# Two-layer HGRN and GLA stack with gated convolutional FFNs

A Trainium2 kernel in raw Bass, and a series of changes to it. Each change is traced through the code, then its result is given.

The kernel runs an HGRN layer and a GLA layer, each followed by an FFN, over 1152 tokens held as nine tiles of 128 in `tm`. SP streams weight units into the ten `ring_raw` slots, and Pool (with ACT for four units of each output projection) splits them into `ring_hi` and `ring_lo`. PE forms products from three matmuls (`mm3`) in the eight PSUM banks, and ACT and DVE evacuate the banks and do the elementwise work. Residual sums and layer norms run on `tm`, and their `ln_*` semaphores count on through four rounds of nine tiles. Every engine has its own instruction block, and explicit semaphore counts order one engine's data against another's.

## The inputs

The reference program's inputs, by name, type and shape:

~~~text
x_prompt: float32 [1, 1024, 1024]
x_sample: float32 [8, 16, 1024]
state_hgrn: float32 [1, 8, 8, 128, 128]
state_gla: float32 [1, 8, 4, 128, 256]
state_ffn_conv: float32 [2, 8, 2, 2816]
lb_param: float32 [3, 1024]
hgrn_w_in: float32 [1, 1024, 4096]
hgrn_w_out: float32 [1, 1024, 1024]
hgrn_norm_g: float32 [1, 128]
gla_w_in: float32 [1, 1024, 3088]
gla_w_gk2: float32 [1, 16, 512]
gla_b_gk2: float32 [1, 512]
gla_w_out: float32 [1, 1024, 1024]
gla_norm_g: float32 [1, 256]
ln_mix_g: float32 [2, 1024]
ln_mix_b: float32 [2, 1024]
ffn_w_up: float32 [2, 1024, 5632]
ffn_conv_w: float32 [2, 3, 2816]
ffn_conv_b: float32 [2, 2816]
ffn_w_down: float32 [2, 2816, 1024]
ln_ffn_g: float32 [2, 1024]
ln_ffn_b: float32 [2, 1024]
~~~

## The kernel

This version passes the check below. Parts that the changes do not touch are left out, as marked.

~~~python
import concourse.bass as bass
from concourse import mybir
from contextlib import ExitStack
P = 128
D = 1024
KD = D // P
PROMPT, STREAMS, STREAM_T = 1024, 8, 16
T = PROMPT + STREAMS * STREAM_T
NT = T // P
PT = PROMPT // P
CH = 384
NC = T // CH
TPC = CH // P
FF = 2816
NFF = FF // P
GROUPS = NFF // 2
DOWN_ALL = (GROUPS - 1) * 2 * NT + 1
W_SLOTS = [4, 5, 2, 3, 6, 7, 8, 9]
DOWN_SLOTS, DOWN_SLOTS_LAST = (4, 5), (1, 2)
R_SLOT = 3
SLOTS = 10
O_AHEAD = [[2, 3], []] + [[_t + 2] for _t in range(2, NT - 2)] + [[], []]
W_ORDER = [("o", 0), ("o", 1)]
# ... lines 24 to 26 left out
HEADS_H, HEADS_G = 8, 4
DV_H, DV_G = 128, 256
RANK = 16
ALPHA = 4.0 ** 0.25
LN_EPS, RMS_EPS = 1e-5, 1e-6
LEVELS = [64, 32, 16, 8, 4, 2, 1]
NL = len(LEVELS)
DEC_FROM = LEVELS.index(STREAM_T // 2)
UNIT = 1024
ROWS = 2 * STREAMS + 4
TAILS = 2 + 2 * STREAMS
JOB_O = (2 * NT, 8 * NT)
JOB_G = 6 * NT
U_H = 0
U_WH = U_H + 4 * HEADS_H
U_F0 = U_WH + 8
U_R = U_F0 + 6 * GROUPS
U_G = U_R + 1
U_WG = U_G + 6 * HEADS_G
U_F1 = U_WG + 8
def w_job(layer, kind, t):
    return JOB_O[layer] + 2 * W_ORDER.index((kind, t))
class Signal:
    def __init__(self, sem, per, base=0):
        self.sem, self.per, self.base = sem, per, base
    def at(self, i, k):
        return i * self.per + (self.base + k)
    def layer(self, n, passes):
        return Signal(self.sem, self.per, n * self.per * passes)
def build(nc, A, out):
    F32, F32R, U8 = mybir.dt.float32, mybir.dt.float32r, mybir.dt.uint8
    ALU, ACT = mybir.AluOpType, mybir.ActivationFunctionType
    AX = mybir.AxisListType
    with ExitStack() as ctx:
        ctx.enter_context(nc.allow_non_contiguous_dma(reason="small parameters"))
        cursor = [1152]
        def place(name, shape, dt, offset=None):
            size = (4 if dt != U8 else 1)
            for s in shape[1:]:
                size *= s
            size = -(-size // 32) * 32
            if offset is None:
                offset = cursor[0]
                cursor[0] += size
            return nc.alloc_sbuf_tensor_at(name, shape, dt, offset=offset)
# ... lines 72 to 75 left out
        ones = place("ones", [P, 1], F32)
        eps_ln = place("eps_ln", [P, 1], F32)
        eps_rms = place("eps_rms", [P, 1], F32)
        stats = place("stats", [P, 2, 2, 6], F32)
        moments = place("moments", [P, NT, 2], F32)
        std = place("std", [P, NT], F32)
        inv_std = place("inv_std", [P, NT], F32)
        xt_hi = place("xt_hi", [P, KD, T], F32R)
        xt_lo_at = cursor[0]
        xt_lo = place("xt_lo", [P, KD, T], F32R)
        tm = place("tm", [P, NT, D], F32)
        ring_hi, ring_lo, ring_raw = [], [], []
        for s in range(SLOTS):
# ... lines 89 to 153 left out
        bank = [ctx.enter_context(nc.psum_tensor(f"bank{i}", [P, 512], F32)) for i in range(8)]
        x2_dram = nc.dram_tensor("x2_scratch", (T, D), F32, kind="Internal").ap()
        def sem(name):
            return ctx.enter_context(nc.semaphore(name))
# ... lines 158 to 165 left out
        tj_hi = sem("tj_hi")
        tj_lo = sem("tj_lo")
        w_done = sem("w_done")
        w_added = sem("w_added")
        ln_moments = sem("ln_moments")
        ln_sqrt = sem("ln_sqrt")
        ln_std = sem("ln_std")
        ln_step = sem("ln_step")
        ln_a = sem("ln_apply")
        ln_done = sem("ln_done")
        res_io = [sem(f"res_io{t}") for t in range(NT)]
        y_out = sem("y_out")
        lnrow_in = sem("lnrow_in")
# ... lines 179 to 198 left out
        SIG = {"h": {k: Signal(sem(f"att_{k}"), v) for k, v in attention_signals("h", DV_H).items()}, "g": {}}
# ... lines 200 to 202 left out
        def ffn_signals():
            s = dict(a_pe=3, a_out=3, conv=3, gelu=1, b_pe=3, mult=3, h_hi=1, h_lo=1, prev=1, tail=2)
            sig = {k: Signal(sem(f"f_{k}"), v) for k, v in s.items()}
            sig["down"] = Signal(sem("f_down"), 2 * NT)
            sig["added"] = Signal(sem("f_added"), 2 * NT)
            return sig
        FSIG = ffn_signals()
        def ffn_sums(layer):
            return (Signal(FSIG["down"].sem, 2 * NT, layer * DOWN_ALL + 1),
                    Signal(FSIG["added"].sem, 2 * NT, layer * (DOWN_ALL - 1 + NT) + NT))
# ... lines 213 to 217 left out
        def blocks(tile, m, n_tokens):
            return tile[:, 0:n_tokens].rearrange("p (g w) -> p g w", w=2 * m)
        def level_tokens(level):
            return T if level >= DEC_FROM else PROMPT
        SECOND_BANKS = (5, 3, 4)
        MERGED = [("level", 0), ("vg", 0), ("vg", 1)]
# ... lines 224 to 226 left out
        def vg_dst(dv, t):
            return bank[6 + t % 2][:, 0:2 * dv]
        def scores(x, t):
            if t == PT:
                return bank[4 + x % 2][:, 0:P]
            return bank[2 * (x % 2) + t // 4][:, (t % 4) * P:(t % 4 + 1) * P]
        def preds_after(x):
            return 2 * (x + 1) + max(0, x - DEC_FROM + 1)
        KIND = {
# ... lines 236 to 242 left out
        WR = 3 * D
        def slot_count(kind, i, s):
            if kind == "h":
                per = 16 if s < 2 else 32
                return i * per + per
            base = slot_base["g"][s]
            per = 16 if s < 2 else 32
            return i * per + (base + per)
# ... lines 251 to 259 left out
        def ffn_uses():
            for slot in range(6):
                used[slot] += GROUPS - (slot in DOWN_SLOTS)
            for slot in DOWN_SLOTS_LAST:
                used[slot] += 1
# ... lines 265 to 272 left out
            used[slot] += 1
        slot_base["f1"] = list(used)
        block = ctx.enter_context(nc.Block())
        @block.sync
        def _(sp):
            sp.dma_start(ident[:], A["c_ident"]).then_inc(ident_in, 16)
            def first_unit(slot, col):
                sp.dma_start(ring_raw[slot][:, :].rearrange("p (k n) -> p k n", k=KD),
                             A["hgrn_w_in"][0][:, col:col + P].rearrange("(k p) n -> p k n", p=P)).then_inc(slot_in[slot], 16)
            first_unit(0, D)
            for t in range(NT):
                src = A["x_prompt"][0, t * P:(t + 1) * P, :] if t < PT else A["x_sample"].rearrange("b s d -> (b s) d")
                sp.dma_start(tm[:, t, :], src).then_inc(x_in[t], 16)
                if t == TPC - 1:
                    first_unit(1, 0)
            for dst, src in ((level_f32, A["c_level"]), (keep_f32, A["c_keep"]),
                             (own_stream, A["c_stream"]),
                             (att["h"]["norm"], A["hgrn_norm_g"][0].partition_broadcast(P))):
                sp.dma_start(dst[:], src).then_inc(const_in, 16)
            for r in range(3):
                sp.dma_start(att["h"]["lb"][:, :, r], A["lb_param"][r].rearrange("(h p) -> p h", p=P)).then_inc(const_in, 16)
            def attention(K, i, first):
                S, w, dv, tile = SIG[K["n"]], K["w"], K["dv"], att[K["n"]]
                if not first:
                    sp.wait_ge(S["q_proj"].sem, S["q_proj"].at(i - 1, 3))
                    sp.wait_ge(S["k_proj"].sem, S["k_proj"].at(i - 1, 3))
                for s, x in () if first else ((0, K["first"]), (1, K["second"])):
                    sp.dma_start(ring_raw[s][:, :].rearrange("p (k n) -> p k n", k=KD),
                                 w[:, bass.ds(i * P + K[x + "c"], P)].rearrange("(k p) n -> p k n", p=P)).then_inc(slot_in[s], 16)
                kk = UNIT // (2 * dv)
                if first and K["n"] == "g":
                    sp.wait_ge(S["r_pe"].sem, 3)
                for u in range(KD // kk):
                    if not first and u == 0:
                        sp.wait_ge(S["vg_pe"].sem, S["vg_pe"].at(i - 1, S["vg_pe"].per))
                    for part, col in ((0, K["vc"]), (1, K["gc"])):
                        dst = ring_raw[2 + u][:, :].rearrange("p (k n) -> p k n", k=kk)[:, :, part * dv:(part + 1) * dv]
                        src = w[u * kk * P:(u + 1) * kk * P, bass.ds(i * dv + col, dv)].rearrange("(k p) n -> p k n", p=P)
                        sp.dma_start(dst, src).then_inc(slot_in[2 + u], 16)
                if K["n"] == "g" and not first:
                    sp.wait_ge(S["z_proj"].sem, S["z_proj"].at(i - 1, 3))
                    sp.dma_start(tile["wgk"][:, :], A["gla_w_gk2"][0][:, bass.ds(i * P, P)]).then_inc(S["wgk_in"].sem, 16)
                if not first:
                    attention_out(K, i - 1)
                    sp.wait_ge(S["stream_out"].sem, S["stream_out"].at(i - 1, 16))
                sp.dma_start(tile["s0"][:, :, :], K["state_in"][:, bass.ds(i, 1), :, :].rearrange("b o k v -> k (b o) v")
                             ).then_inc(S["s0_in"].sem, 16)
            def attention_out(K, i):
                S, tile = SIG[K["n"]], att[K["n"]]
                sp.wait_ge(S["chain"].sem, S["chain"].at(i, PT))
                sp.dma_start(K["state_out"][bass.ds(i, 1), :, :].rearrange("o k v -> k (o v)"),
                             tile["chain"][:, PT - 1, :]).then_inc(S["state_out"].sem, 16)
                sp.wait_ge(S["s0new"].sem, S["s0new"].at(i, STREAMS))
                sp.dma_start(K["stream_out"][:, bass.ds(i, 1), :, :].rearrange("b o k v -> k (b o) v"),
                             tile["s0"][:, :, :]).then_inc(S["stream_out"].sem, 16)
            def out_unit(w, u):
                half, kp = u // 4, u % 4
                sp.dma_start(ring_raw[W_SLOTS[u]][:, :].rearrange("p (k n) -> p k n", k=2),
                             w[kp * 2 * P:(kp + 1) * 2 * P, half * 512:(half + 1) * 512].rearrange("(k p) n -> p k n", p=P)
                             ).then_inc(slot_in[W_SLOTS[u]], 16)
            def out_units(K, w):
                S, heads = SIG[K["n"]], K["heads"]
                for u in range(4):
                    if u == (2 if K["n"] == "h" else 0):
                        sp.wait_ge(S["vg_pe"].sem, S["vg_pe"].at(heads - 1, NT))
                    out_unit(w, u)
                attention_out(K, heads - 1)
                sp.wait_ge(S["o_pe"].sem, S["o_pe"].at(heads, 0))
                for u in range(4, 7):
                    out_unit(w, u)
                sp.wait_ge(S["final"].sem, S["final"].at(heads, 0))
                out_unit(w, 7)
            def residual_in(layer, src):
                for t in range(NT):
                    sp.wait_ge(tj_done, w_job(layer, "o", t) + 2)
                    sp.dma_start(tm[:, t, :], src(t)).then_inc(res_io[t], 16)
            def before_ffn(K, layer, src):
                S = SIG[K["n"]]
                up_units(layer, 0, False, (0,))
                for name in ("state_out", "stream_out"):
                    sp.wait_ge(S[name].sem, S[name].at(K["heads"], 0))
                lnrows(layer, "mix", ln_att)
                ffn_rows(layer)
                residual_in(layer, src)
            def ffn_rows(layer):
                sp.dma_start(rows_in[0:2 * STREAMS, :],
                             A["state_ffn_conv"][layer].rearrange("b j f -> (b j) f")).then_inc(rows_sem, 16)
                sp.dma_start(rows_in[2 * STREAMS:2 * STREAMS + 3, :], A["ffn_conv_w"][layer]).then_inc(rows_sem, 16)
                sp.dma_start(rows_in[ROWS - 1:ROWS, :], A["ffn_conv_b"][layer:layer + 1, :]).then_inc(rows_sem, 16)
            def up_units(layer, j, waits, tiles=(0, 1)):
                F = {k: v.layer(layer, NFF) for k, v in FSIG.items()}
                for u in tiles:
                    for part, done in ((0, "a_pe"), (1, "b_pe")):
                        if waits:
                            sp.wait_ge(F[done].sem, (j * 2 + (u - 2)) * 3 + (F[done].base + 3))
                        sp.dma_start(ring_raw[2 * u + part][:, :].rearrange("p (k n) -> p k n", k=KD),
                                     A["ffn_w_up"][layer][:, bass.ds(j * (2 * P) + (part * FF + u * P), P)]
                                     .rearrange("(k p) n -> p k n", p=P)).then_inc(slot_in[2 * u + part], 16)
            def down_units(layer, j, waits, slots=DOWN_SLOTS):
                if waits:
                    dn = ffn_sums(layer)[0]
                    sp.wait_ge(dn.sem, j * dn.per + dn.base)
                for u in range(2):
                    sp.dma_start(ring_raw[slots[u]][:, :], A["ffn_w_down"][layer][bass.ds(j * (2 * P) + u * P, P), :]
                                 ).then_inc(slot_in[slots[u]], 16)
            def lnrows(layer, kind, dst):
                for j, name in enumerate((f"ln_{kind}_g", f"ln_{kind}_b")):
                    sp.dma_start(dst[j][:, :], A[name][layer].partition_broadcast(P)).then_inc(lnrow_in, 16)
            def ffn(layer):
                sp.wait_ge(w_done, (2 * layer + 2) * NT)
                up_units(layer, 0, False, (1,))
                up_units(layer, 1, True)
                down_units(layer, 0, False)
                with sp.Fori(2, GROUPS) as j:
                    up_units(layer, j, True)
                    down_units(layer, j - 1, True)
                F = {k: v.layer(layer, NFF) for k, v in FSIG.items()}
                sp.wait_ge(F["a_pe"].sem, F["a_pe"].at(NFF - 1, 3))
                down_units(layer, GROUPS - 1, False, DOWN_SLOTS_LAST)
                if layer == 0:
                    sp.dma_start(ring_raw[0][:, :].rearrange("p (k n) -> p k n", k=KD),
                                 A["gla_w_in"][0][:, 0:P].rearrange("(k p) n -> p k n", p=P)).then_inc(slot_in[0], 16)
                    sp.wait_ge(F["b_pe"].sem, F["b_pe"].at(NFF - 1, 3))
                    sp.dma_start(ring_raw[R_SLOT][:, 0:KD * RANK].rearrange("p (k n) -> p k n", k=KD),
                                 A["gla_w_in"][0][:, WR:WR + RANK].rearrange("(k p) n -> p k n", p=P)
                                 ).then_inc(slot_in[R_SLOT], 16)
                    sp.dma_start(att["g"]["norm"][:, :], A["gla_norm_g"][0].partition_broadcast(P)).then_inc(const_in, 16)
                    sp.dma_start(att["g"]["wgk"][:, :], A["gla_w_gk2"][0][:, 0:P]).then_inc(SIG["g"]["wgk_in"].sem, 16)
                    sp.dma_start(att["g"]["bgk"][:, :], A["gla_b_gk2"][0].rearrange("(h p) -> p h", p=P)).then_inc(const_in, 16)
                F = FSIG["tail"].layer(layer, NFF)
                sp.wait_ge(F.sem, F.at(NFF - 1, 2))
                lnrows(layer, "ffn", ln_ffn)
                sp.wait_ge(tails_cp, 6 * (layer + 1))
                sp.dma_start(out["conv_p"][layer, 0], tails_out[0:2, :]).then_inc(tails_dma, 16)
                sp.dma_start(out["conv_s"][layer].rearrange("b j f -> (b j) f"), tails_out[2:TAILS, :]).then_inc(tails_dma, 16)
            attention(KIND["h"], 0, True)
            with sp.Fori(1, HEADS_H) as i:
                attention(KIND["h"], i, False)
            out_units(KIND["h"], A["hgrn_w_out"][0])
            before_ffn(KIND["h"], 0, lambda t: A["x_prompt"][0, t * P:(t + 1) * P, :] if t < PT
                       else A["x_sample"].rearrange("b s d -> (b s) d"))
            ffn(0)
            for t in range(NT):
                if t == NT - 2:
                    sp.wait_ge(FSIG["down"].sem, DOWN_ALL)
                    sp.dma_start(ring_raw[1][:, :].rearrange("p (k n) -> p k n", k=KD),
                                 A["gla_w_in"][0][:, D // 2:D // 2 + P].rearrange("(k p) n -> p k n", p=P)).then_inc(slot_in[1], 16)
                sp.wait_ge(ln_done, NT + t + 1)
                sp.dma_start(x2_dram[t * P:(t + 1) * P, :], tm[:, t, :]).then_inc(res_io[t], 16)
            attention(KIND["g"], 0, True)
            with sp.Fori(1, HEADS_G) as i:
                attention(KIND["g"], i, False)
            out_units(KIND["g"], A["gla_w_out"][0])
            before_ffn(KIND["g"], 1, lambda t: x2_dram[t * P:(t + 1) * P, :])
            ffn(1)
            for t in range(NT):
                sp.wait_ge(ln_done, 3 * NT + t + 1)
                dst = out["y_prompt"][0, t * P:(t + 1) * P, :] if t < PT else out["y_sample"].rearrange("b s d -> (b s) d")
                sp.dma_start(dst, tm[:, t, :]).then_inc(y_out, 16)
            sp.wait_ge(y_out, 16 * NT)
            sp.wait_ge(tails_dma, 64)
            for name in ("state_out", "stream_out"):
                sp.wait_ge(SIG["g"][name].sem, SIG["g"][name].at(HEADS_G, 0))
        @block.gpsimd
        def _(pool):
            pool.wait_ge(start_dve, 1)
            pool.memset(att["h"]["a"][:, :, :], 0.0)
            pool.memset(att["h"]["qz"][:, :, :], 0.0).then_inc(start_pool, 1)
            def split(unit, slot, count, width=UNIT, by_act=0, skipped=0):
                if by_act:
                    pool.wait_ge(w_hi, by_act)
                    nc.gpsimd.tensor_tensor(ring_lo[slot][:, 0:width], ring_raw[slot][:, 0:width],
                                            ring_hi[slot][:, 0:width].bitcast(F32), ALU.subtract).then_inc(unit_split, 1)
                    return
                pool.wait_ge(slot_in[slot], count)
                nc.gpsimd.tensor_tensor(ring_hi[slot][:, 0:width], ring_raw[slot][:, 0:width],
                                        ones[:, :].to_broadcast([P, width]), ALU.mult).then_inc(unit_hi, 1)
                pool.wait_ge(unit_hi, unit + (1 - skipped))
                nc.gpsimd.tensor_tensor(ring_lo[slot][:, 0:width], ring_raw[slot][:, 0:width],
                                        ring_hi[slot][:, 0:width].bitcast(F32), ALU.subtract).then_inc(unit_split, 1)
            def head_units(K, i, s0=0):
                for s in range(s0, K["units"]):
                    split(i * K["units"] + (K["unit0"] + s), s, slot_count(K["n"], i, s), skipped=(0 if K["n"] == "h" else 4))
            def out_units(layer, base, unit0):
                for u, slot in enumerate(W_SLOTS):
                    split(unit0 + u, slot, 16 * (base[slot] + 1), by_act=(4 * layer + u - 3 if u >= 4 else 0), skipped=4 * layer)
            def ffn_units(base, unit0, skipped):
                def up(j, unit):
                    for s in range(4):
                        split(unit + s, s, (j + 1) * 16 + 16 * base[s], skipped=skipped)
                def down(j, unit):
                    for u, slot in enumerate(DOWN_SLOTS):
                        split(unit + u, slot, (j + 1) * 16 + 16 * base[slot], skipped=skipped)
                up(0, unit0)
                with pool.Fori(1, GROUPS) as j:
                    up(j, j * 6 + (unit0 - 2))
                    down(j - 1, j * 6 + (unit0 + 2))
                for u, slot in enumerate(DOWN_SLOTS_LAST):
                    split(unit0 + (6 * GROUPS - 2 + u), slot, 16 * (base[slot] + GROUPS + 1), skipped=skipped)
            with pool.Fori(0, HEADS_H) as i:
                head_units(KIND["h"], i)
            out_units(0, slot_base["wh"], U_WH)
            ffn_units(slot_base["f0"], U_F0, 4)
            split(U_R, R_SLOT, 16 * (slot_base["r"][R_SLOT] + 1), KD * RANK, skipped=4)
            split(U_G, 0, slot_count("g", 0, 0), skipped=4)
            split(U_G + 1, 1, slot_count("g", 0, 1), skipped=4)
            pool.wait_ge(FSIG["down"].sem, DOWN_ALL)
            pool.wait_ge(ln_done, 2 * NT)
            pool.memset(att["g"]["a"][:, :, :], 0.0)
            pool.memset(att["g"]["qz"][:, :, :], 0.0).then_inc(start_pool, 1)
            head_units(KIND["g"], 0, 2)
            with pool.Fori(1, HEADS_G) as i:
                head_units(KIND["g"], i)
            out_units(1, slot_base["wg"], U_WG)
            ffn_units(slot_base["f1"], U_F1, 8)
        @block.tensor
        def _(pe):
            def mm3(dst, w_hi, w_lo, x_hi, x_lo, start, stop):
                nc.tensor.matmul(dst, w_hi, x_hi, start=start, stop=False)
                nc.tensor.matmul(dst, w_hi, x_lo, start=False, stop=False)
                return nc.tensor.matmul(dst, w_lo, x_hi, start=False, stop=stop)
            def project_feature_major(slot, banks, done, before=None, chunks=range(NC)):
                for c in chunks:
                    if before:
# ... lines 497 to 510 left out
            def attention(K, i, first, last_):
                n, dv = K["n"], K["dv"]
                S, tile = SIG[n], att[n]
                U = i * K["units"] + K["unit0"]
                npj = S["kvp_pe"].per
                def wait(name, it, k):
                    pe.wait_ge(S[name].sem, S[name].at(it, k))
                if not last_ and not first:
                    pe.wait_ge(unit_split, U + 1)
                    wait("pred", i - 1, S["pred"].per)
                    project_feature_major(0, (0, 1, 2), S[K["first"] + "_proj"].sem)
                elif first and n == "h":
                    for c in range(NC):
# ... lines 524 to 527 left out
                        for slot, banks, x in ((0, (0, 1, 2), "first"), (1, SECOND_BANKS, "second")):
                            if c == 0:
                                pe.wait_ge(unit_split, slot + 1)
                            project_feature_major(slot, banks, S[K[x] + "_proj"].sem, chunks=(c,))
                if not first:
# ... lines 533 to 578 left out
                    def bank_ready(c):
                        if n == "h" and c == 0:
                            wait("chain", i - 1, 512 // dv)
                        else:
                            wait("s0new", i - 1, {"h": (0, 4, 8), "g": (2, 6, 8)}[n][c])
# ... lines 584 to 656 left out
            def ffn(layer, unit0):
                F = {k: v.layer(layer, NFF) for k, v in FSIG.items()}
                DN, AD = ffn_sums(layer)
# ... lines 660 to 665 left out
                def up(j, unit, first=False):
                    for u in range(2):
                        f = j * 2 + u
                        pe.wait_ge(unit_split, unit + (2 * u + 1))
                        pe.wait_ge(F["a_out"].sem, F["a_out"].at(f, 0))
                        def ready(c):
                            if first and u == 0:
                                if c == NC - 1:
                                    pe.wait_ge(ln_done, (2 * layer + 1) * NT)
                                    transpose_tile(NT - 1, w_job(layer, "n", NT - 1))
                                pe.wait_ge(tj_lo, w_job(layer, "n", TPC * (c + 1) - 1) + 2)
                        project_feature_major(2 * u, (0, 1, 2), F["a_pe"].sem, before=ready)
                        pe.wait_ge(unit_split, unit + (2 * u + 2))
                        if first and u == 0:
                            pe.wait_ge(params_rd, layer + 1)
                        pe.wait_ge(F["mult"].sem, F["mult"].at(f, 0))
                        project_feature_major(2 * u + 1, (3, 4, 5), F["b_pe"].sem)
# ... lines 683 to 688 left out
                def down(j, g, unit):
                    pe.wait_ge(unit_split, unit + 2)
                    pe.wait_ge(F["h_lo"].sem, F["h_lo"].at(j * 2 + 1, 1))
                    parts = [(g, u, DOWN_SLOTS[u]) for u in range(2)]
                    for t in range(NT):
                        for n in range(2):
                            pe.wait_ge(AD.sem, AD.at(j, max(0, 2 * t + n - 1)))
                            down_tile(t, n, parts, True, True).then_inc(DN.sem, 1)
# ... lines 697 to 714 left out
                def next_operand(t):
                    pe.wait_ge(ln_done, NT + t + 1)
                    transpose_tile(t, JOB_G + 2 * t)
                def gla_first(c):
                    S = SIG["g"]
# ... lines 720 to 772 left out
        def _(act):
            def activate(*a, **k):
                return nc.scalar.activation(*a, **k)
            def take_transposed(t, job, b0=4):
                for hf in range(2):
                    act.wait_ge(tj_done, job + hf + 1)
                    activate(xt_hi[:, 4 * hf:4 * hf + 4, t * P:(t + 1) * P],
                             bank[b0 + hf][:, :].rearrange("p (k n) -> p k n", k=4), ACT.Copy).then_inc(tj_hi, 1)
            def ln_std_of(t, n):
                act.wait_ge(ln_moments, n + 1)
                activate(std[:, t:t + 1], moments[:, t, 1:2], ACT.Sqrt, bias=eps_ln[:, :]).then_inc(ln_sqrt, 1)
# ... lines 784 to 786 left out
                def wait(name, it, k):
                    act.wait_ge(S[name].sem, S[name].at(it, k))
                def cols(c):
                    return slice(c * CH, (c + 1) * CH)
# ... lines 791 to 810 left out
                def rms():
                    p = i - 1
                    wait("squares", p, NT)
                    activate(tile["rms"][:, :], tile["ss"][:, :], ACT.Sqrt, scale=1.0 / dv, bias=eps_rms[:, :]).then_inc(S["rms"].sem, 1)
# ... lines 815 to 895 left out
            def out_projection(layer):
                for u in range(4, 8):
                    slot = W_SLOTS[u]
                    if u == 7:
                        for t in range(2):
                            take_transposed(t, w_job(layer, "o", t))
                    act.wait_ge(slot_in[slot], 16 * (slot_base["wh" if layer == 0 else "wg"][slot] + 1))
                    activate(ring_hi[slot][:, :], ring_raw[slot][:, :], ACT.Copy).then_inc(w_hi, 1)
                for t in range(NT):
                    for x in O_AHEAD[t]:
# ... lines 906 to 910 left out
            def ffn(layer):
                F = {k: v.layer(layer, NFF) for k, v in FSIG.items()}
                DN, _ = ffn_sums(layer)
                def wait(name, f, k):
                    act.wait_ge(F[name].sem, F[name].at(f, k))
                def tile(j, u, g, first=False):
                    f = j * 2 + u
                    for c in range(NC):
                        wait("a_pe", f, c + 1)
                        if c == 0 and not first:
                            wait("tail", f - 2, 2)
                        n = min(PROMPT, (c + 1) * CH) - c * CH
                        last = activate(ax[u][:, 2 + c * CH:2 + c * CH + n], bank[c][:, 0:n], ACT.Copy)
                        if n < CH:
                            dst = ax[u][:, 2 + PROMPT:].rearrange("p (s w) -> p s w", s=STREAMS)[:, :, 2:]
                            last = activate(dst, bank[c][:, n:CH].rearrange("p (s w) -> p s w", s=STREAMS), ACT.Copy)
                        last.then_inc(F["a_out"].sem, 1)
                    wait("conv", f, 3)
                    activate(cv[u][:, :], cv[u][:, :], ACT.Gelu_apprx_tanh).then_inc(F["gelu"].sem, 1)
                    wait("mult", f, 3)
                    if not first:
                        act.wait_ge(DN.sem, DN.at(j - 1, 0))
                    activate(h_hi[g][u][:, :], cv[u][:, :], ACT.Copy).then_inc(F["h_hi"].sem, 1)
                tile(0, 0, 0, True)
                tile(0, 1, 0, True)
                with act.Fori(0, GROUPS // 2) as pair:
                    j = pair * 2 + 1
                    for u in range(2):
                        tile(j, u, 1)
                    for u in range(2):
                        tile(j + 1, u, 0)
                for b in range(6):
                    act.wait_ge(tails_pe, 6 * layer + b + 1)
                    w = 512 if b < 5 else 256
                    activate(tails_out[:, b * 512:b * 512 + w], bank[b % 3][0:TAILS, 0:w], ACT.Copy).then_inc(tails_cp, 1)
                def take_r(c):
                    for x in range(c * TPC, (c + 1) * TPC):
                        act.wait_ge(res_io[x], 32)
                    act.wait_ge(SIG["g"]["r_pe"].sem, c + 1)
                    activate(rt[:, c * TPC:(c + 1) * TPC, :], bank[3][0:RANK, 0:CH].rearrange("p (t n) -> p t n", n=P),
                             ACT.Copy).then_inc(SIG["g"]["rt"].sem, 1)
                for t in range(NT):
                    if layer == 0 and t >= 2:
                        take_transposed(t - 2, JOB_G + 2 * (t - 2))
                    ln_std_of(t, (2 * layer + 1) * NT + t)
                    if layer == 0 and t >= TPC + 2 and (t - TPC - 2) % TPC == 0:
                        take_r((t - TPC - 2) // TPC)
                if layer == 0:
                    for t in (NT - 2, NT - 1):
                        take_transposed(t, JOB_G + 2 * t)
                    take_r(NC - 1)
            act.wait_ge(start_dve, 1)
            for t in range(NT):
                take_transposed(t, 2 * t, 6)
            act.wait_ge(prep, 2)
            activate(att["h"]["lbx"][:, :, :], att["h"]["lbx"][:, :, :], ACT.Exp).then_inc(prep, 1)
            attention(KIND["h"], 0, True, False)
            with act.Fori(1, HEADS_H) as i:
# ... lines 969 to 971 left out
            ffn(0)
            act.wait_ge(const_in, 16 * 9)
            attention(KIND["g"], 0, True, False)
            with act.Fori(1, HEADS_G) as i:
# ... lines 976 to 980 left out
        def _(dve):
            V = nc.vector
            def take_transposed(t, job, b0=4):
                for hf in range(2):
                    dve.wait_ge(tj_hi, job + hf + 1)
                    V.tensor_tensor(xt_lo[:, 4 * hf:4 * hf + 4, t * P:(t + 1) * P],
                                    bank[b0 + hf][:, :].rearrange("p (k n) -> p k n", k=4),
                                    xt_hi[:, 4 * hf:4 * hf + 4, t * P:(t + 1) * P].bitcast(F32), ALU.subtract).then_inc(tj_lo, 1)
            def ln_stats(t, n):
                for hf in range(2):
                    last = V.bn_stats(stats[:, t % 2, hf, :], tm[:, t, hf * 512:(hf + 1) * 512])
                last.then_inc(ln_step, 1)
                dve.wait_ge(ln_step, n + 1)
                V.bn_aggr(moments[:, t, :], stats[:, t % 2, :, :]).then_inc(ln_moments, 1)
            def ln_apply(t, n, rows):
                dve.wait_ge(ln_sqrt, n + 1)
                V.reciprocal(inv_std[:, t:t + 1], std[:, t:t + 1]).then_inc(ln_std, 1)
                V.scalar_tensor_tensor(tm[:, t, :], tm[:, t, :], moments[:, t, 0:1], rows[0][:, :], ALU.subtract, ALU.mult
                                       ).then_inc(ln_a, 1)
                dve.wait_ge(ln_std, n + 1)
                dve.wait_ge(ln_a, n + 1)
                V.scalar_tensor_tensor(tm[:, t, :], tm[:, t, :], inv_std[:, t:t + 1], rows[1][:, :], ALU.mult, ALU.add
                                       ).then_inc(ln_done, 1)
            def attention(K, i, first, last_):
                n, dv = K["n"], K["dv"]
                S, tile = SIG[n], att[n]
                def wait(name, it, k):
                    dve.wait_ge(S[name].sem, S[name].at(it, k))
                def cols(c):
                    return slice(c * CH, (c + 1) * CH)
# ... lines 1011 to 1019 left out
                if not last_:
                    if n == "h":
                        wait("k_sig", i, 3)
                        V.tensor_scalar(tile["c1"][:, :], tile["c1"][:, :], tile["span"][:, bass.ds(i, 1), 0],
                                        tile["floor"][:, bass.ds(i, 1), 0], ALU.mult, ALU.add).then_inc(S["forget"].sem, 1)
                        wait("forget", i, 1)
                        V.tensor_scalar(tile["k"][:, :], tile["c1"][:, :], -1.0, 1.0, ALU.mult, ALU.add).then_inc(S["forget"].sem, 1)
                        wait("log_f", i, 1)
                        src = tile["c0"]
                    else:
                        for c in range(NC):
                            wait("z_abs", i, c + 1)
                            V.tensor_scalar(tile["c1"][:, cols(c)], bank[c][:, 0:CH], tile["bcol"][:, :], 0.0,
                                            ALU.add, ALU.min).then_inc(S["z_min"].sem, 1)
                        wait("z_min", i, 3)
                        wait("z_log", i, 1)
# ... lines 1036 to 1038 left out
                        src = tile["c1"]
                    V.tensor_tensor_scan(tile["b"][:, :], keep[:, :], src[:, :], 0.0, ALU.mult, ALU.add).then_inc(S["scanned"].sem, 1)
                    wait("scanned", i, 1)
                    def sub(x):
# ... lines 1043 to 1048 left out
                        V.tensor_tensor(blocks(c, m, level_tokens(x)), b, b[:, :, m - 1:m].to_broadcast([P, b.shape[1], 2 * m]),
                                        ALU.subtract).then_inc(S["sub"].sem, 1)
                    def decay(x):
                        m, c = LEVELS[x], tile["c0"] if x % 2 == 0 else tile["c1"]
# ... lines 1053 to 1130 left out
                def wait(name, it, k):
                    dve.wait_ge(S[name].sem, S[name].at(it, k))
# ... lines 1133 to 1192 left out
            def out_projection(layer):
# ... lines 1194 to 1196 left out
                for t in range(NT):
                    for half in range(2):
# ... lines 1199 to 1202 left out
                        x = tm[:, t, half * 512:(half + 1) * 512]
                        V.scalar_tensor_tensor(x, x, ALPHA, bank[6 + half][:, :], ALU.mult, ALU.add).then_inc(w_added, 1)
                        for x in O_AHEAD[t] if half == 0 else ():
                            take_transposed(x, w_job(layer, "o", x))
# ... lines 1207 to 1212 left out
            def scale_residual(t, layer):
                V.tensor_scalar(tm[:, t, :], tm[:, t, :], ALPHA, None, ALU.mult).then_inc(FSIG["added"].sem, 1)
            def ffn(layer):
                F = {k: v.layer(layer, NFF) for k, v in FSIG.items()}
                DN, AD = ffn_sums(layer)
                def wait(name, f, k):
                    dve.wait_ge(F[name].sem, F[name].at(f, k))
                dve.wait_ge(DN.sem, DN.at(0, 0))
                V.tensor_copy(params[:, :, :], bank[3][:, 0:NFF * ROWS].rearrange("p (f r) -> p f r", r=ROWS)).then_inc(params_rd, 1)
                dve.wait_ge(ln_done, (2 * layer + 1) * NT)
                for u in range(2):
                    V.memset(ax[u][:, 0:2], 0.0)
# ... lines 1225 to 1227 left out
                def param(f, r):
                    return params[:, bass.ds(f, 1), 2 * STREAMS + r]
# ... lines 1230 to 1247 left out
                def keep_tail(f, u):
                    dec = ax[u][:, 2 + PROMPT:].rearrange("p (s w) -> p s w", s=STREAMS)
                    V.tensor_copy(tails[:, bass.ds(f, 1), 0:2], ax[u][:, PROMPT:PROMPT + 2].unsqueeze(1)).then_inc(F["tail"].sem, 1)
                    V.tensor_copy(tails[:, bass.ds(f, 1), 2:TAILS].rearrange("p o (s w) -> p (o s) w", s=STREAMS),
                                  dec[:, :, STREAM_T:STREAM_T + 2]).then_inc(F["tail"].sem, 1)
                def multiply(f, u):
                    wait("gelu", f, 1)
                    for c in range(NC):
                        wait("b_pe", f, c + 1)
                        x = cv[u][:, c * CH:(c + 1) * CH]
                        V.tensor_tensor(x, x, bank[3 + c][:, 0:CH], ALU.mult).then_inc(F["mult"].sem, 1)
                def split(f, u, g):
                    wait("h_hi", f, 1)
                    V.tensor_tensor(h_lo[g][u][:, :], cv[u][:, :], h_hi[g][u][:, :].bitcast(F32), ALU.subtract
                                    ).then_inc(F["h_lo"].sem, 1)
                def add_down(j, t, take=None):
                    for n in range(2):
                        dve.wait_ge(DN.sem, DN.at(j, 2 * t + n + 1))
                        x = tm[:, t, n * 512:(n + 1) * 512]
                        V.tensor_tensor(x, x, bank[6 + n][:, :], ALU.add).then_inc(AD.sem, 1)
                        if take and n == 0:
                            if t == 2:
                                dve.wait_ge(tails_dma, 32)
                            take(t - 2, JOB_G + 2 * (t - 2))
                def group(j, g, down):
                    for u in range(2):
                        f = j * 2 + u
                        conv(f, u)
                        keep_tail(f, u)
                        multiply(f, u)
                        if u == 0:
                            split(f, u, g)
                    if down:
                        for t in range(NT):
                            if t == 0:
                                dve.wait_ge(AD.sem, AD.at(j - 1, 0))
                            add_down(j - 1, t)
                    split(j * 2 + 1, 1, g)
# ... lines 1286 to 1289 left out
                    group(j + 1, 0, True)
                group(GROUPS - 2, 1, True)
                group(GROUPS - 1, 0, False)
                dve.wait_ge(AD.sem, AD.at(GROUPS - 2, 0))
                dve.wait_ge(lnrow_in, 32 * (2 * layer + 2))
                n0 = (2 * layer + 1) * NT
                for t in range(NT):
                    add_down(GROUPS - 2, t, take_transposed if layer == 0 and t >= 2 else None)
                    dve.wait_ge(AD.sem, AD.at(GROUPS - 2, 2 * t + 2))
                    ln_stats(t, n0 + t)
                    ln_apply(t, n0 + t, ln_ffn)
                if layer == 0:
                    for t in (NT - 2, NT - 1):
                        take_transposed(t, JOB_G + 2 * t)
            V.memset(ones[:, :], 1.0)
            V.memset(eps_ln[:, :], LN_EPS)
            V.memset(eps_rms[:, :], RMS_EPS).then_inc(start_dve, 1)
# ... lines 1307 to 1318 left out
            dve.wait_ge(prep, 4)
            V.reciprocal(h["span"][:, :, :], h["lbs"][:, :, :]).then_inc(prep, 1)
            dve.wait_ge(prep, 5)
            V.tensor_tensor(h["floor"][:, :, :], h["span"][:, :, :], h["lbx"][:, :, 0:1], ALU.mult).then_inc(prep, 1)
            dve.wait_ge(prep, 6)
            V.tensor_scalar(h["span"][:, :, :], h["floor"][:, :, :], -1.0, 1.0, ALU.mult, ALU.add).then_inc(prep, 1)
            dve.wait_ge(prep, 7)
            dve.wait_ge(start_pool, 1)
# ... lines 1327 to 1340 left out
_INS = ["x_prompt", "x_sample", "state_hgrn", "state_gla", "state_ffn_conv", "lb_param", "hgrn_w_in", "hgrn_w_out",
        "hgrn_norm_g", "gla_w_in", "gla_w_gk2", "gla_b_gk2", "gla_w_out", "gla_norm_g", "ln_mix_g", "ln_mix_b",
        "ffn_w_up", "ffn_conv_w", "ffn_conv_b", "ffn_w_down", "ln_ffn_g", "ln_ffn_b"]
_OUTS = [("y_prompt", (1, PROMPT, D)), ("y_sample", (STREAMS, STREAM_T, D)),
# ... lines 1345 to 1347 left out
def kernel(**inputs):
# ... lines 1349 to 1366 left out
    for name in _INS:
        arrays[f"in_{name}"] = _np.ascontiguousarray(inputs[name])
        ins[name] = nc.dram_tensor(f"in_{name}", arrays[f"in_{name}"].shape, _mybir.dt.float32, kind="ExternalInput").ap()
    for name, a in consts.items():
        arrays[f"in_{name}"] = a
        ins[name] = nc.dram_tensor(f"in_{name}", a.shape, _mybir.dt.from_np(a.dtype), kind="ExternalInput").ap()
    for name, shape in _OUTS:
        outs[name] = nc.dram_tensor(f"out_{name}", shape, _mybir.dt.float32, kind="ExternalOutput").ap()
# ... lines 1375 to 1378 left out
~~~

## The check

Each version is built for the chip and then run in the instruction-level simulator with its race detector on. The run must end, and the outputs must be finite and agree with the reference within bounds. A version can fail by a data race (a PSUM bank conflict among them), a semaphore race, a deadlock, NaN or inf, wrong values, a read of memory that it has not written, or a refusal by the build. The simulator fills memory that was never written with NaN and refuses most reads of bytes that still belong to an earlier tile.

## Change 1, to the kernel above

~~~diff
--- before.py
+++ after.py
@@ -998,7 +998,7 @@
                 V.scalar_tensor_tensor(tm[:, t, :], tm[:, t, :], moments[:, t, 0:1], rows[0][:, :], ALU.subtract, ALU.mult
                                        ).then_inc(ln_a, 1)
                 dve.wait_ge(ln_std, n + 1)
-                dve.wait_ge(ln_a, n + 1)
+                dve.wait_ge(ln_a, n + 1 - (n // (2 * NT)) * NT)
                 V.scalar_tensor_tensor(tm[:, t, :], tm[:, t, :], inv_std[:, t:t + 1], rows[1][:, :], ALU.mult, ALU.add
                                        ).then_inc(ln_done, 1)
             def attention(K, i, first, last_):
~~~

The change lowers, for `n` of `2 * NT` and above, the count of `ln_a` that `ln_apply` waits for before its second `scalar_tensor_tensor`, by `NT`. Two things are to be checked: whether the lowered count of `ln_a` is reached only once the same tile's first `scalar_tensor_tensor` has completed, and whether the threshold equals the increments `ln_a` has received in every round that calls `ln_apply`.

`ln_apply` puts three instructions on DVE's queue: a `V.reciprocal` that raises `ln_std`, a `V.scalar_tensor_tensor` that writes `tm[:, t, :]` and raises `ln_a`, and a second one that reads `tm[:, t, :]`. Each call raises `ln_std` and `ln_a` once, so call `n` finds `ln_a` at up to `n` from earlier calls. `NT` is 9. At `n` = 18 the earlier calls have left 18, and the new threshold is 18 + 1 - 9 = 10. The wait passes before this tile's write has counted. `dve.wait_ge(ln_std, n + 1)` covers the reciprocal alone, which stands ahead of the write.

For `n` from 0 to 17 the threshold is `n + 1`, the exact count. From 18 on it is nine short in every call; in layer 1's FFN round, `n0` = 27 gives 19 against 27 increments already made.

The Trainium skill's page "VectorE: DVE Perf Modes" states that the DRAIN between two Vector instructions does not make a read after a write safe. The second `scalar_tensor_tensor` therefore races the first on `tm`.

Verdict: it fails with a data race.

Result: the version failed with a data race.

~~~text
RaceCondition: Single-core race (core 0)
READ(tm_62) without proper synchronization with prior op WRITE(tm_62) which is DVE instruction #1798, but this READ is only synchronized with DVE instructions through #1797.
Prior Instruction I-12816 : DVE TensorScalarPtr out=[dt.float32@tm_62_set:[[9216, 128], [1, 1024]]] in=[dt.float32@tm_62_set:[[9216, 128], [1, 1024]], dt.float32@moments_57_set:[[18, 128], [1, 1]], dt.float32@ln_att0_93_set:[[1024, 128], [1, 1024]]] op0=AluOpType.subtract reverse0=False op1=AluOpType.mult reverse1=False apply_transpose=False is_tensor_scalar_addr=False is_scalar_tensor_tensor=True is_tensor_tensor_scan=False negate_second_output=False  update:S[ln_apply]++1
[cut]
~~~

## Change 2, to the kernel above

~~~diff
--- before.py
+++ after.py
@@ -79,6 +79,7 @@
         stats = place("stats", [P, 2, 2, 6], F32)
         moments = place("moments", [P, NT, 2], F32)
         std = place("std", [P, NT], F32)
+        neg_mean = place("neg_mean", [P, NT], F32)
         inv_std = place("inv_std", [P, NT], F32)
         xt_hi = place("xt_hi", [P, KD, T], F32R)
         xt_lo_at = cursor[0]
@@ -169,6 +170,9 @@
         w_added = sem("w_added")
         ln_moments = sem("ln_moments")
         ln_sqrt = sem("ln_sqrt")
+        ln_neg = sem("ln_neg")
+        ln_centered = sem("ln_centered")
+        ln_scaled = sem("ln_scaled")
         ln_std = sem("ln_std")
         ln_step = sem("ln_step")
         ln_a = sem("ln_apply")
@@ -450,6 +454,11 @@
                 pool.wait_ge(unit_hi, unit + (1 - skipped))
                 nc.gpsimd.tensor_tensor(ring_lo[slot][:, 0:width], ring_raw[slot][:, 0:width],
                                         ring_hi[slot][:, 0:width].bitcast(F32), ALU.subtract).then_inc(unit_split, 1)
+            def add_shift(layer):
+                pool.wait_ge(lnrow_in, 32 * (2 * layer + 2))
+                for t in range(NT):
+                    pool.wait_ge(ln_scaled, layer * NT + t + 1)
+                    nc.gpsimd.tensor_tensor(tm[:, t, :], tm[:, t, :], ln_ffn[1][:, :], ALU.add).then_inc(ln_done, 1)
             def head_units(K, i, s0=0):
                 for s in range(s0, K["units"]):
                     split(i * K["units"] + (K["unit0"] + s), s, slot_count(K["n"], i, s), skipped=(0 if K["n"] == "h" else 4))
@@ -475,6 +484,7 @@
             ffn_units(slot_base["f0"], U_F0, 4)
             split(U_R, R_SLOT, 16 * (slot_base["r"][R_SLOT] + 1), KD * RANK, skipped=4)
             split(U_G, 0, slot_count("g", 0, 0), skipped=4)
+            add_shift(0)
             split(U_G + 1, 1, slot_count("g", 0, 1), skipped=4)
             pool.wait_ge(FSIG["down"].sem, DOWN_ALL)
             pool.wait_ge(ln_done, 2 * NT)
@@ -485,6 +495,7 @@
                 head_units(KIND["g"], i)
             out_units(1, slot_base["wg"], U_WG)
             ffn_units(slot_base["f1"], U_F1, 8)
+            add_shift(1)
         @block.tensor
         def _(pe):
             def mm3(dst, w_hi, w_lo, x_hi, x_lo, start, stop):
@@ -952,6 +963,8 @@
                 for t in range(NT):
                     if layer == 0 and t >= 2:
                         take_transposed(t - 2, JOB_G + 2 * (t - 2))
+                    act.wait_ge(ln_neg, layer * NT + t + 1)
+                    activate(tm[:, t, :], tm[:, t, :], ACT.Identity, bias=neg_mean[:, t:t + 1]).then_inc(ln_centered, 1)
                     ln_std_of(t, (2 * layer + 1) * NT + t)
                     if layer == 0 and t >= TPC + 2 and (t - TPC - 2) % TPC == 0:
                         take_r((t - TPC - 2) // TPC)
@@ -998,7 +1011,7 @@
                 V.scalar_tensor_tensor(tm[:, t, :], tm[:, t, :], moments[:, t, 0:1], rows[0][:, :], ALU.subtract, ALU.mult
                                        ).then_inc(ln_a, 1)
                 dve.wait_ge(ln_std, n + 1)
-                dve.wait_ge(ln_a, n + 1)
+                dve.wait_ge(ln_a, n + 1 - (n // (2 * NT)) * NT)
                 V.scalar_tensor_tensor(tm[:, t, :], tm[:, t, :], inv_std[:, t:t + 1], rows[1][:, :], ALU.mult, ALU.add
                                        ).then_inc(ln_done, 1)
             def attention(K, i, first, last_):
@@ -1260,15 +1273,13 @@
                     wait("h_hi", f, 1)
                     V.tensor_tensor(h_lo[g][u][:, :], cv[u][:, :], h_hi[g][u][:, :].bitcast(F32), ALU.subtract
                                     ).then_inc(F["h_lo"].sem, 1)
-                def add_down(j, t, take=None):
+                def add_down(j, t, between=None):
                     for n in range(2):
                         dve.wait_ge(DN.sem, DN.at(j, 2 * t + n + 1))
                         x = tm[:, t, n * 512:(n + 1) * 512]
                         V.tensor_tensor(x, x, bank[6 + n][:, :], ALU.add).then_inc(AD.sem, 1)
-                        if take and n == 0:
-                            if t == 2:
-                                dve.wait_ge(tails_dma, 32)
-                            take(t - 2, JOB_G + 2 * (t - 2))
+                        if between and n == 0:
+                            between(t)
                 def group(j, g, down):
                     for u in range(2):
                         f = j * 2 + u
@@ -1293,11 +1304,27 @@
                 dve.wait_ge(AD.sem, AD.at(GROUPS - 2, 0))
                 dve.wait_ge(lnrow_in, 32 * (2 * layer + 2))
                 n0 = (2 * layer + 1) * NT
+                def scale_centered(t):
+                    dve.wait_ge(ln_sqrt, n0 + t + 1)
+                    V.reciprocal(inv_std[:, t:t + 1], std[:, t:t + 1]).then_inc(ln_std, 1)
+                    dve.wait_ge(ln_std, n0 + t + 1)
+                    dve.wait_ge(ln_centered, layer * NT + t + 1)
+                    V.scalar_tensor_tensor(tm[:, t, :], tm[:, t, :], inv_std[:, t:t + 1], ln_ffn[0][:, :], ALU.mult, ALU.mult
+                                           ).then_inc(ln_scaled, 1)
+                def between(t):
+                    if t >= 1:
+                        scale_centered(t - 1)
+                    if layer == 0 and t >= 2:
+                        if t == 2:
+                            dve.wait_ge(tails_dma, 32)
+                        take_transposed(t - 2, JOB_G + 2 * (t - 2))
                 for t in range(NT):
-                    add_down(GROUPS - 2, t, take_transposed if layer == 0 and t >= 2 else None)
+                    add_down(GROUPS - 2, t, between)
                     dve.wait_ge(AD.sem, AD.at(GROUPS - 2, 2 * t + 2))
                     ln_stats(t, n0 + t)
-                    ln_apply(t, n0 + t, ln_ffn)
+                    dve.wait_ge(ln_moments, n0 + t + 1)
+                    V.tensor_scalar(neg_mean[:, t:t + 1], moments[:, t, 0:1], -1.0, None, ALU.mult).then_inc(ln_neg, 1)
+                scale_centered(NT - 1)
                 if layer == 0:
                     for t in (NT - 2, NT - 1):
                         take_transposed(t, JOB_G + 2 * t)
~~~

The change splits the FFN layer norm's apply step across ACT (centring), DVE (scaling) and Pool (`add_shift`), and adjusts the `ln_a` threshold. Two things are to be checked: whether `add_shift(0)`, ahead of `split(U_G + 1, ...)`, waits only on work that can finish without later Pool instructions, and whether the new `ln_a` threshold in `ln_apply` matches the increments `ln_a` receives in each round.

`add_shift(0)` waits for `lnrow_in` 64, which is 32 from each of SP's two `lnrows` calls in layer 0. Per tile it waits for `ln_scaled`, raised on DVE by `scale_centered` after ACT's `ln_sqrt` and `ln_centered`; ACT in turn waits for DVE's `ln_moments` and `ln_neg`. At tile `t` ACT and DVE also take the transpose of tile `t - 2`, whose `next_operand` needs the `ln_done` of an add already made in this Pool loop. `take_r` at `t` = 5 needs stores of tiles 0 to 2 and `r_pe`, whose weights are unit `U_R`, split above. SP loads unit `U_G + 1`, split after the loop, only once `ln_done` has reached `NT + 7` and `f_down` has reached `DOWN_ALL`, so none of PE's work ahead of the last down tile can wait on its split. The chain leads back to earlier tiles and earlier units. On `tm`, `ln_neg`, `ln_centered`, `ln_scaled` and `ln_done` order each step.

FFN rounds now call `scale_centered`, so `ln_a` gains 9 in each mix round. For `n` = 0 to 8 the threshold is `n + 1`; for 18 to 26 it is 10 to 18, exactly the tile's own increment. `scale_centered` keeps `ln_std` at `n + 1`, and nine adds per `add_shift` bring `ln_done` to 36 in all.

Verdict: it passes the check.

Result: the version passed the check.

## Change 3, to the kernel above

~~~diff
--- before.py
+++ after.py
@@ -276,15 +276,12 @@
         @block.sync
         def _(sp):
             sp.dma_start(ident[:], A["c_ident"]).then_inc(ident_in, 16)
-            def first_unit(slot, col):
-                sp.dma_start(ring_raw[slot][:, :].rearrange("p (k n) -> p k n", k=KD),
-                             A["hgrn_w_in"][0][:, col:col + P].rearrange("(k p) n -> p k n", p=P)).then_inc(slot_in[slot], 16)
-            first_unit(0, D)
             for t in range(NT):
                 src = A["x_prompt"][0, t * P:(t + 1) * P, :] if t < PT else A["x_sample"].rearrange("b s d -> (b s) d")
                 sp.dma_start(tm[:, t, :], src).then_inc(x_in[t], 16)
                 if t == TPC - 1:
-                    first_unit(1, 0)
+                    sp.dma_start(ring_raw[0][:, :].rearrange("p (k n) -> p k n", k=KD),
+                                 A["hgrn_w_in"][0][:, D:D + P].rearrange("(k p) n -> p k n", p=P)).then_inc(slot_in[0], 16)
             for dst, src in ((level_f32, A["c_level"]), (keep_f32, A["c_keep"]),
                              (own_stream, A["c_stream"]),
                              (att["h"]["norm"], A["hgrn_norm_g"][0].partition_broadcast(P))):
@@ -296,12 +293,16 @@
                 if not first:
                     sp.wait_ge(S["q_proj"].sem, S["q_proj"].at(i - 1, 3))
                     sp.wait_ge(S["k_proj"].sem, S["k_proj"].at(i - 1, 3))
-                for s, x in () if first else ((0, K["first"]), (1, K["second"])):
+                for s, x in ((0, K["first"]), (1, K["second"])):
+                    if first and s == 0:
+                        continue
+                    if first and K["n"] == "g" and s == 1:
+                        sp.wait_ge(FSIG["down"].sem, DOWN_ALL)
+                        sp.wait_ge(ln_done, 2 * NT)
+                        sp.wait_ge(S["r_pe"].sem, 3)
                     sp.dma_start(ring_raw[s][:, :].rearrange("p (k n) -> p k n", k=KD),
                                  w[:, bass.ds(i * P + K[x + "c"], P)].rearrange("(k p) n -> p k n", p=P)).then_inc(slot_in[s], 16)
                 kk = UNIT // (2 * dv)
-                if first and K["n"] == "g":
-                    sp.wait_ge(S["r_pe"].sem, 3)
                 for u in range(KD // kk):
                     if not first and u == 0:
                         sp.wait_ge(S["vg_pe"].sem, S["vg_pe"].at(i - 1, S["vg_pe"].per))
@@ -309,8 +310,9 @@
                         dst = ring_raw[2 + u][:, :].rearrange("p (k n) -> p k n", k=kk)[:, :, part * dv:(part + 1) * dv]
                         src = w[u * kk * P:(u + 1) * kk * P, bass.ds(i * dv + col, dv)].rearrange("(k p) n -> p k n", p=P)
                         sp.dma_start(dst, src).then_inc(slot_in[2 + u], 16)
-                if K["n"] == "g" and not first:
-                    sp.wait_ge(S["z_proj"].sem, S["z_proj"].at(i - 1, 3))
+                if K["n"] == "g":
+                    if not first:
+                        sp.wait_ge(S["z_proj"].sem, S["z_proj"].at(i - 1, 3))
                     sp.dma_start(tile["wgk"][:, :], A["gla_w_gk2"][0][:, bass.ds(i * P, P)]).then_inc(S["wgk_in"].sem, 16)
                 if not first:
                     attention_out(K, i - 1)
@@ -337,11 +339,9 @@
                         sp.wait_ge(S["vg_pe"].sem, S["vg_pe"].at(heads - 1, NT))
                     out_unit(w, u)
                 attention_out(K, heads - 1)
-                sp.wait_ge(S["o_pe"].sem, S["o_pe"].at(heads, 0))
-                for u in range(4, 7):
+                sp.wait_ge(S["final"].sem, S["final"].at(heads, 0))
+                for u in range(4, 8):
                     out_unit(w, u)
-                sp.wait_ge(S["final"].sem, S["final"].at(heads, 0))
-                out_unit(w, 7)
             def residual_in(layer, src):
                 for t in range(NT):
                     sp.wait_ge(tj_done, w_job(layer, "o", t) + 2)
~~~

The change reorders SP's weight loads: `first_unit` goes, `attention` issues first-head loads of slot 1 and `wgk`, and `out_units` issues its last four after `final`. Two things are to be checked: whether `wgk` is loaded once per head with `wgk_in` counting accordingly, and whether `ring_raw[1]` gets exactly one load for the `"g"` first head, matching `slot_count` and the split that reads it.

In `ffn(0)` SP still loads `att["g"]["wgk"]` from columns `0:P` and raises `wgk_in` by 16. `attention` now issues a `wgk` load whenever `K["n"] == "g"`, and its `z_proj` wait applies only `if not first`. Head 0 gets two loads and `wgk_in` gains 32 instead of 16. This is a fault, but SP reaches that second load after the slot loads of the same call.

SP's loop over `x2_dram` still loads `ring_raw[1]` at `t == NT - 2`. `attention(KIND["g"], 0, True)` then skips slot 0 and loads `ring_raw[1]` again, after waits on `down`, `ln_done` and `r_pe`. The first load signals on `slot_in[1]`, which is not among the three.

The Trainium skill's page "DMA: Bandwidth & Descriptors" says that sharing a queue does not order two DMAs; only the completion semaphore does. The two writes of `ring_raw[1]` race. `slot_in[1]` also gains 32 where `slot_count("g", 0, 1)` allows 16, so head 1's threshold is met before head 1's load.

Verdict: it fails with a data race.

Result: the version failed with a data race.

~~~text
RaceCondition: Single-core race (core 0)
WRITE(ring_raw1_68) without proper synchronization with prior op WRITE(ring_raw1_68) that updates slot_in1 to 336, but this WRITE only waited on slot_in1 >= 320. Both are SDMA packets (numbered per (queue, engine) ring, over the whole run, in the order their producers registered them): prior is packets on HWDGE queue of SP (qSPDynamicHW) engines 0,1,2,3,4,5,6,7,8,9,10,11,12,13,14,15 (#193 on engine 0); current is packets on HWDGE queue of SP (qSPDynamicHW) engines 0,1,2,3,4,5,6,7,8,9,10,11,12,13,14,15 (#196 on engine 0): same ring (engine 0), but no packet from #193 up to (not including) #196  [cut]
[cut]
~~~

## Change 4, to the kernel above

~~~diff
--- before.py
+++ after.py
@@ -397,7 +397,6 @@
                                  A["gla_w_in"][0][:, WR:WR + RANK].rearrange("(k p) n -> p k n", p=P)
                                  ).then_inc(slot_in[R_SLOT], 16)
                     sp.dma_start(att["g"]["norm"][:, :], A["gla_norm_g"][0].partition_broadcast(P)).then_inc(const_in, 16)
-                    sp.dma_start(att["g"]["wgk"][:, :], A["gla_w_gk2"][0][:, 0:P]).then_inc(SIG["g"]["wgk_in"].sem, 16)
                     sp.dma_start(att["g"]["bgk"][:, :], A["gla_b_gk2"][0].rearrange("(h p) -> p h", p=P)).then_inc(const_in, 16)
                 F = FSIG["tail"].layer(layer, NFF)
                 sp.wait_ge(F.sem, F.at(NFF - 1, 2))
@@ -413,10 +412,6 @@
                        else A["x_sample"].rearrange("b s d -> (b s) d"))
             ffn(0)
             for t in range(NT):
-                if t == NT - 2:
-                    sp.wait_ge(FSIG["down"].sem, DOWN_ALL)
-                    sp.dma_start(ring_raw[1][:, :].rearrange("p (k n) -> p k n", k=KD),
-                                 A["gla_w_in"][0][:, D // 2:D // 2 + P].rearrange("(k p) n -> p k n", p=P)).then_inc(slot_in[1], 16)
                 sp.wait_ge(ln_done, NT + t + 1)
                 sp.dma_start(x2_dram[t * P:(t + 1) * P, :], tm[:, t, :]).then_inc(res_io[t], 16)
             attention(KIND["g"], 0, True)
@@ -438,53 +433,48 @@
             pool.wait_ge(start_dve, 1)
             pool.memset(att["h"]["a"][:, :, :], 0.0)
             pool.memset(att["h"]["qz"][:, :, :], 0.0).then_inc(start_pool, 1)
-            def split(unit, slot, count, width=UNIT, by_act=0, skipped=0):
-                if by_act:
-                    pool.wait_ge(w_hi, by_act)
-                    nc.gpsimd.tensor_tensor(ring_lo[slot][:, 0:width], ring_raw[slot][:, 0:width],
-                                            ring_hi[slot][:, 0:width].bitcast(F32), ALU.subtract).then_inc(unit_split, 1)
-                    return
+            def split(unit, slot, count, width=UNIT):
                 pool.wait_ge(slot_in[slot], count)
                 nc.gpsimd.tensor_tensor(ring_hi[slot][:, 0:width], ring_raw[slot][:, 0:width],
                                         ones[:, :].to_broadcast([P, width]), ALU.mult).then_inc(unit_hi, 1)
-                pool.wait_ge(unit_hi, unit + (1 - skipped))
+                pool.wait_ge(unit_hi, unit + 1)
                 nc.gpsimd.tensor_tensor(ring_lo[slot][:, 0:width], ring_raw[slot][:, 0:width],
                                         ring_hi[slot][:, 0:width].bitcast(F32), ALU.subtract).then_inc(unit_split, 1)
-            def head_units(K, i, s0=0):
-                for s in range(s0, K["units"]):
-                    split(i * K["units"] + (K["unit0"] + s), s, slot_count(K["n"], i, s), skipped=(0 if K["n"] == "h" else 4))
-            def out_units(layer, base, unit0):
+            def head_units(K, i):
+                for s in range(K["units"]):
+                    split(i * K["units"] + (K["unit0"] + s), s, slot_count(K["n"], i, s))
+            def out_units(base, unit0):
                 for u, slot in enumerate(W_SLOTS):
-                    split(unit0 + u, slot, 16 * (base[slot] + 1), by_act=(4 * layer + u - 3 if u >= 4 else 0), skipped=4 * layer)
-            def ffn_units(base, unit0, skipped):
+                    split(unit0 + u, slot, 16 * (base[slot] + 1))
+            def ffn_units(base, unit0):
                 def up(j, unit):
                     for s in range(4):
-                        split(unit + s, s, (j + 1) * 16 + 16 * base[s], skipped=skipped)
+                        split(unit + s, s, (j + 1) * 16 + 16 * base[s])
                 def down(j, unit):
                     for u, slot in enumerate(DOWN_SLOTS):
-                        split(unit + u, slot, (j + 1) * 16 + 16 * base[slot], skipped=skipped)
+                        split(unit + u, slot, (j + 1) * 16 + 16 * base[slot])
                 up(0, unit0)
                 with pool.Fori(1, GROUPS) as j:
                     up(j, j * 6 + (unit0 - 2))
                     down(j - 1, j * 6 + (unit0 + 2))
                 for u, slot in enumerate(DOWN_SLOTS_LAST):
-                    split(unit0 + (6 * GROUPS - 2 + u), slot, 16 * (base[slot] + GROUPS + 1), skipped=skipped)
+                    split(unit0 + (6 * GROUPS - 2 + u), slot, 16 * (base[slot] + GROUPS + 1))
             with pool.Fori(0, HEADS_H) as i:
                 head_units(KIND["h"], i)
-            out_units(0, slot_base["wh"], U_WH)
-            ffn_units(slot_base["f0"], U_F0, 4)
-            split(U_R, R_SLOT, 16 * (slot_base["r"][R_SLOT] + 1), KD * RANK, skipped=4)
-            split(U_G, 0, slot_count("g", 0, 0), skipped=4)
-            split(U_G + 1, 1, slot_count("g", 0, 1), skipped=4)
+            out_units(slot_base["wh"], U_WH)
+            ffn_units(slot_base["f0"], U_F0)
+            split(U_R, R_SLOT, 16 * (slot_base["r"][R_SLOT] + 1), KD * RANK)
+            split(U_G, 0, slot_count("g", 0, 0))
             pool.wait_ge(FSIG["down"].sem, DOWN_ALL)
             pool.wait_ge(ln_done, 2 * NT)
             pool.memset(att["g"]["a"][:, :, :], 0.0)
             pool.memset(att["g"]["qz"][:, :, :], 0.0).then_inc(start_pool, 1)
-            head_units(KIND["g"], 0, 2)
+            for s in range(1, KIND["g"]["units"]):
+                split(U_G + s, s, slot_count("g", 0, s))
             with pool.Fori(1, HEADS_G) as i:
                 head_units(KIND["g"], i)
-            out_units(1, slot_base["wg"], U_WG)
-            ffn_units(slot_base["f1"], U_F1, 8)
+            out_units(slot_base["wg"], U_WG)
+            ffn_units(slot_base["f1"], U_F1)
         @block.tensor
         def _(pe):
             def mm3(dst, w_hi, w_lo, x_hi, x_lo, start, stop):
~~~

The change drops two early SP loads for the `"g"` first head and makes Pool's `split` write `ring_hi` for every unit, without `by_act` and `skipped`. Two things are to be checked: whether `ring_hi` in `W_SLOTS[4:8]` has a single writer ordered before its readers, and whether SP still issues the head-0 loads that the waits on `slot_in[1]` and `wgk_in` count on.

`W_SLOTS[4:8]` is 6, 7, 8, 9. ACT's `out_projection` is untouched: for `u` in `range(4, 8)` it waits for `slot_in[slot]` at `16 * (base + 1)` in effect, writes `ring_hi[slot]` with `ACT.Copy` and raises `w_hi`. In the version it starts from, Pool waited for `w_hi` on these units and wrote only `ring_lo`. Now `split` waits for that same `slot_in[slot]` count and writes `ring_hi[slot]` itself with `ALU.mult`. One DMA releases both writers. `unit_hi` orders Pool's own two instructions, and ACT's `w_hi` no longer holds Pool back. The first such pair is `u` = 4, slot 6, in layer 0.

At the second place, SP has lost the loads of `ring_raw[1]` and `wgk` for the `"g"` head 0. `attention` takes `() if first` for slots 0 and 1 and guards `wgk` with `not first`, so `split(U_G + s, ...)` at `s` = 1 lacks its load. That stall lies behind the whole of `ffn(0)`; `out_units(slot_base["wh"], U_WH)` runs before it, and there the two writes of `ring_hi` race.

Verdict: it fails with a data race.

Result: the version failed with a data race.

~~~text
RaceCondition: Single-core race (core 0)
WRITE(ring_hi6_81) without proper synchronization with prior op WRITE(ring_hi6_81) which is Activation instruction #460, but this WRITE is only synchronized with Activation instructions through #448.
Prior Instruction I-9890 : ACT Activation wait:S[slot_in6]>=16 out=[dt.float32r@ring_hi6_81_set:[[1024, 128], [1, 1024]]] in=[dt.float32@ring_raw6_83_set:[[1024, 128], [1, 1024]], 0, 1, 0] func=ActivationFunctionType.Copy  update:S[w_hi]++1
Current Instruction I-747 :  PL TensorTensor wait:S[slot_in6]>=16 out=[dt.float32r@ring_hi6_81_set:[[1024, 128], [1, 1024]]] in=[dt.float32@ring_raw6_83_set:[[1024, 128], [1, 1024]], dt.float32@ones_53_set:[[1, 128], [0, 1024]]] op=AluOpType.mult  update:S[unit_hi]++1
~~~
